# A change to a kernel

A Trainium2 kernel in Tile. Each change is traced through the code before it is run; then its result is given, and at the end why.

## The inputs

From the reference program:

~~~python
D_MODEL = 1024
BATCH = 1
SEQ = 256
DEPTH = 1
DEC_BATCH = 1
DEC_SEQ = 2048
PAST_LEN = 128
GLA_HEADS = 4
GLA_WIDTH = D_MODEL // 2
GLA_DV = GLA_WIDTH // GLA_HEADS
GLA_DK = GLA_DV // 2
GLA_KWIDTH = GLA_HEADS * GLA_DK
GLA_GATE_RANK = 16
GLA_GATE_TAU = 16.0
GLA_CHUNK = 64
SGU_HEADS = 4
SGU_WIDTH = D_MODEL // 4
SGU_HEAD_DIM = SGU_WIDTH // SGU_HEADS
SGU_CHUNK = 128
POOL_WINDOWS = (2, 4, 8, 16)
POOL_GROUPS = len(POOL_WINDOWS)
POOL_WIDTH = D_MODEL // 4
POOL_GROUP_DIM = POOL_WIDTH // POOL_GROUPS
MIX_WIDTH = GLA_WIDTH + SGU_WIDTH + POOL_WIDTH
D_FF = ((8 * D_MODEL // 3 + 127) // 128) * 128
EPS = 1e-6
IN_PARTS = (GLA_KWIDTH, GLA_KWIDTH, GLA_WIDTH, GLA_WIDTH, 2 * GLA_GATE_RANK,
            SGU_WIDTH, SGU_WIDTH, POOL_WIDTH)
IN_WIDTH = sum(IN_PARTS)
IN_SPLITS = tuple(int(s) for s in np.cumsum(IN_PARTS)[:-1])
kernel_name = "hybrid_gla_sgu_pool_encoder"
_first_inputs = setup_inputs
_narrow_inputs = setup_inputs
~~~

The reference program's inputs, by name, type and shape:

~~~text
x_prompt: float32 [1, 256, 1024]
x_sample: float32 [1, 2048, 1024]
norm1_g: float32 [1, 1024]
w_in: float32 [1, 1024, 2336]
gla_gate_w2: float32 [1, 2, 16, 256]
gla_gate_b: float32 [1, 2, 256]
gla_norm_g: float32 [1, 512]
sgu_ln_g: float32 [1, 256]
sgu_ln_b: float32 [1, 256]
sgu_w: float32 [1, 4, 128, 128]
sgu_b: float32 [1, 4, 128]
pool_w: float32 [1, 4, 64, 64]
pool_scale: float32 [1, 256]
w_o: float32 [1, 1024, 1024]
norm2_g: float32 [1, 1024]
w_ffn_in: float32 [1, 1024, 5632]
conv_w: float32 [1, 3, 2816]
conv_b: float32 [1, 2816]
w_ffn_out: float32 [1, 2816, 1024]
norm_f: float32 [1024]
~~~

## The kernel

This version passes the check below. Parts that the changes do not touch are left out, as marked.

~~~python
import heapq
from contextlib import ExitStack
import numpy as np
import concourse.bass as bass
import concourse.tile as tile
from concourse import mybir
from concourse._compat import with_exitstack
F32 = mybir.dt.float32
F32R = mybir.dt.float32r
U8 = mybir.dt.uint8
AF = mybir.ActivationFunctionType
ALU = mybir.AluOpType
PSUM = bass.MemoryType.PSUM
DRAM = bass.MemoryType.DRAM
P = 128
D = 1024
KD = D // P
S_SAMPLE = 2048
S_PROMPT = 256
T = S_SAMPLE + S_PROMPT
NT = T // P
DFF = 2816
NJ = DFF // P
EPS = 1e-6
W1C = 1312
W2C = 1024
NRAW = 4
NAO = 10
NSR = 3
NT1 = 6
NRG = 3
NX = 4
AB = dict(acc=2, sq=1, hh=2, rb=1)
HG = 4
PG = 1
PA = 8
S2 = (8, 2, 1)
FG = (11,3,6,13,5,2)
FF = (3, 2, 4, 3, 1, 0)
GD0 = (2, 2, 2, 5, 2, 2)
GF0 = (1, 1, 1, 2, 1, 1)
GD1 = (2, 2, 2, 2, 2, 2)
GF1 = (1, 1, 1, 2, 1, 1)
HP = (5, 3, 3, 3)
HL = (2, 2)
BM = (12, 9, 1, 6, 3)
MAN = ("DVE", "Activation", "Pool", "SP")
G1 = (0, 512, 896, 1312)
PARTS = (4, 3, 3, 4, 4, 4)
NU = max(PARTS)
CW = 292
C_ID = 0
C_TF = 128
C_TB = 256
C_MF = 384
C_MB = 512
C_CI = 640
C_IW = 642
C_EL = 644
C_ER = 660
C_N = 676
V_G1 = 0
V_SO = 8
V_G2 = 16
V_NF = 24
V_SB = 32
V_CW = 36
V_CB = V_CW + 3 * NJ
V_N = V_CB + NJ
CH = 288
BLOCKS = [
# ... lines 72 to 75 left out
SUPERS = (((13, 3),), ((10, 3),), ((6, 4),), ((2, 4),), ((0, 2), (16, 2)))
EARLY = 2
class Pipe:
    def __init__(self):
        self.pos, self.n, self.heap = 0, 0, []
    def add(self, gen, delay=0):
        self.n += 1
        heapq.heappush(self.heap, (self.pos + delay, self.n, gen))
    def step(self):
        at, n, gen = heapq.heappop(self.heap)
        try:
            d = next(gen)
        except StopIteration:
            return
        heapq.heappush(self.heap, (max(at, self.pos) + d, n, gen))
    def tick(self):
        self.pos += 1
        while self.heap and self.heap[0][0] <= self.pos:
            self.step()
    def flush(self):
        while self.heap:
            self.step()
@with_exitstack
def trunk(ctx: ExitStack, tc: tile.TileContext, xT, wa, wb, gw2, gb, rows, wsT, plw, wo, w1, w2, vec, cst, yT):
    nc = tc.nc
    V, SC, GP, TE, SY = nc.vector, nc.scalar, nc.gpsimd, nc.tensor, nc.sync
    const = ctx.enter_context(tc.tile_pool(name="const", bufs=1))
    rawp = ctx.enter_context(tc.tile_pool(name="rawp", bufs=NRAW, side="right"))
    psp = ctx.enter_context(tc.tile_pool(name="psp", bufs=1, space=PSUM))
    dr = ctx.enter_context(tc.tile_pool(name="dr", bufs=1, space=DRAM))
    ctx.enter_context(tc.manual_schedule(engines={mybir.EngineType.PE}))
    def ps(name):
        return psp.tile([P, 512], F32, tag="ps", name=name, bufs=5)
    def pmt(name):
        return psp.tile([P, 512], F32, tag="pm", name=name, bufs=3)
    def rawt(name):
        return rawp.tile([P, 1024], F32, tag="raw", name=name)
    d_q = [dr.tile([P, 512], F32, name=f"dq{i}") for i in range(NT)]
    d_o = [dr.tile([P, 512], F32, name=f"do{i}") for i in range(NT)]
    d_e = [dr.tile([P, 512], F32, name=f"de{i}") for i in range(NT)]
    d_c = [dr.tile([P, 2, 2, P], F32, name=f"dc{i}") for i in range(NT)]
    d_w = [dr.tile([P, KD, P], F32, name=f"dw{c}") for c in range(KD)]
    tiles_of = [[i for s, n in runs for i in range(s, s + n)] for runs in SUPERS]
    d_x = [dr.tile([P, KD, len(ts) * P], F32, name=f"dx{u}") for u, ts in enumerate(tiles_of)]
    d_h = [dr.tile([P, KD, len(ts) * P], F32, name=f"dh{u}") for u, ts in enumerate(tiles_of[:EARLY])]
    d_b = {(b, kk): dr.tile([P, 7, CW], F32, name=f"db{b}_{kk}") for b in range(1, len(BLOCKS)) for kk in range(4)}
    cs = const.tile([P, C_N], F32, name="cs")
    vc = const.tile([P, V_N], F32, name="vc")
    ident = cs[:, C_ID:C_ID + P]
    tri = const.tile([P, 2, P], F32R, name="tri")
    cin = const.tile([P, 2], F32R, name="cin")
    msk = const.tile([P, 2, P], U8, name="msk")
    ones = const.tile([P, P], F32, name="ones")
    V.memset(ones, 1.0)
    mhalf = const.tile([P, 8], F32, name="mhalf")
    V.memset(mhalf, -0.5)
    rr = const.tile([P, NT], F32, name="rr")
    rh = const.tile([P, NT], F32, name="rh")
    cc = const.tile([P, NT, 4], F32, name="cc")
    r2 = const.tile([P, NT], F32, name="r2")
    def split(hi, lo, src, scale=None, eng=None):
        if scale is None:
            SC.activation(hi, src, AF.Copy)
            (eng or V).tensor_tensor(out=lo, in0=src, in1=hi.bitcast(F32), op=ALU.subtract)
        else:
            SC.activation(hi, src, AF.Copy, scale=scale)
            V.scalar_tensor_tensor(out=lo, in0=src, scalar=scale, in1=hi.bitcast(F32),
                                   op0=ALU.mult, op1=ALU.subtract)
    def mm3(out, lh, ll, rhs_h, rhs_l, first, last):
        TE.matmul(out, lh, rhs_h, start=first, stop=False)
        TE.matmul(out, lh, rhs_l, start=False, stop=False)
        TE.matmul(out, ll, rhs_h, start=False, stop=last)
    h4 = lambda t_: t_.rearrange("p (h d) -> p h d", h=4)
    v4 = lambda t_: t_.rearrange("p (h e d) -> p h e d", h=4, e=2)
    pipe, hpipe, opipe, hjobs = Pipe(), Pipe(), Pipe(), []
    SC.preload_act_table_set("natural_log_exp_and_others")
    pre = {}
    def pool(name, bufs, side=None):
        return tc.alloc_tile_pool(name=name, bufs=bufs, side=side, reuse_waits="tile")
    xpool = pool("xpool", 2)
    if True:
# ... lines 157 to 160 left out
        wh = [wp.tile([P, 2, W1C], F32R, name=f"wk{k}") for k in range(KD)]
        XW = 16 + P
        PAD = 8
        xs, post = {}, {}
        def load1(i):
            xt = xpool.tile([P, KD, P], F32, tag="xt", name="xt")
            SY.dma_start(out=xt, in_=xT[i])
            xs[i] = [xt]
        def prep1(i):
            xt = xs[i][0]
            xh = xpool.tile([P, KD, P], F32R, tag="xh", name="xh")
            xl = xpool.tile([P, KD, P], F32R, tag="xl", name="xl")
            split(xh, xl, xt)
            sq = sp.tile([P, KD, P], F32, tag="sq", name="sq", bufs=1)
            SC.activation(sq, xt, AF.Square)
            GP.tensor_tensor(out=sq[:, 0:4], in0=sq[:, 0:4], in1=sq[:, 4:8], op=ALU.add)
            GP.tensor_tensor(out=sq[:, 0:2], in0=sq[:, 0:2], in1=sq[:, 2:4], op=ALU.add)
            GP.tensor_tensor(out=sq[:, 0], in0=sq[:, 0], in1=sq[:, 1], op=ALU.add)
            xs[i] = (xh, xl, sq)
        load1(0)
        SY.dma_start(out=vc, in_=vec)
        HW1 = W1C // 2
        for k in range(KD):
# ... lines 184 to 188 left out
            if k == 0:
                prep1(0)
                load1(1)
            if k == 1:
                prep1(1)
        SY.dma_start(out=cs, in_=cst)
        V.tensor_copy(cin, cs[:, C_CI:C_CI + 2])
        V.tensor_copy(tri[:, 0, :], cs[:, C_TF:C_TF + P])
        V.tensor_copy(tri[:, 1, :], cs[:, C_TB:C_TB + P])
        V.tensor_copy(msk[:, 0, :], cs[:, C_MF:C_MF + P])
        V.tensor_copy(msk[:, 1, :], cs[:, C_MB:C_MB + P])
        zr = rawt("zr")[0:98]
        for r in range(3):
            SY.dma_start(out=zr[32 * r:32 * r + 32, 0:512], in_=gw2)
        SY.dma_start(out=zr[96:98, 0:512], in_=gb)
        zw = sp.tile([98, 512], F32R, name="zw", bufs=1)
        SC.activation(zw, zr[:, 0:512], AF.Copy)
        V.tensor_tensor(out=zw[32:64], in0=zr[32:64, 0:512], in1=zw[32:64].bitcast(F32), op=ALU.subtract)
        zl = sp.tile([98, 512], F32R, tag="qd", name="zl", bufs=1)
        V.tensor_tensor(out=zl[96:98], in0=zr[96:98, 0:512], in1=zw[96:98].bitcast(F32), op=ALU.subtract)
        SY.dma_start(out=zw[97:98].bitcast(F32), in_=zl[97:98].bitcast(F32))
        pw = sp.tile([P, 2, P], F32, name="pw", bufs=1)
        SY.dma_start(out=pw, in_=plw)
        NZ = 2
        af = [sp.tile([P, 512], F32, name=f"af{i}", bufs=1) for i in range(NZ)]
        ab = [sp.tile([P, 512], F32, name=f"ab{i}", bufs=1) for i in range(NZ)]
        for t_ in af + ab:
            GP.memset(t_, 0.0)
        lrs = [sp.tile([98, P], F32R, name=f"lrs{i}", bufs=1) for i in range(NZ)]
        for t_ in lrs:
            GP.memset(t_[96:98].bitcast(F32), 1.0)
        def stat1(i):
            pss = ps("pss")
            TE.matmul(pss[:, 0:1], xs[i][2][:, 0], ones[:, 0:1], start=True, stop=True)
            ms = sp.tile([P, 1], F32, tag="ms", name="ms")
            V.tensor_scalar(out=ms, in0=pss[:, 0:1], scalar1=1.0 / D, scalar2=EPS, op0=ALU.mult, op1=ALU.add)
            GP.tensor_tensor(out=rr[:, i:i + 1], in0=ms, in1=mhalf[:, 0:1], op=ALU.pow)
            GP.tensor_scalar(out=rh[:, i:i + 1], in0=rr[:, i:i + 1], scalar1=0.5, scalar2=None, op0=ALU.mult)
        def evac1(i, p1, pm, g):
            c0, c1 = G1[g], G1[g + 1]
            SC.activation(p1[:, c0:c1], pm[g][:, 0:c1 - c0], AF.Copy, scale=rr[:, i:i + 1])
        def main1(tiles):
            p1 = {i: sp.tile([P, W1C], F32, tag="p1", name="p1", bufs=3) for i in tiles}
            pm = {i: [(ps if n else pmt)(f"pm{g}") for g in range(3)] for n, i in enumerate(tiles)}
            def mm(i, k, g):
                xh, xl, _ = xs[i]
                c0, c1 = G1[g], G1[g + 1]
                mm3(pm[i][g][:, 0:c1 - c0], xh[:, k], xl[:, k], wh[k][:, 0, c0:c1], wh[k][:, 1, c0:c1], k == 0, k == KD - 1)
                pipe.tick()
            if tiles[0] in (0, NT - 1):
                for k in range(KD):
                    for i in tiles:
                        for g in (2, 0, 1):
                            mm(i, k, g)
                    if k == 4:
                        for i in tiles:
                            stat1(i)
                for n, i in enumerate(tiles):
                    for g in (2, 0, 1):
                        evac1(i, p1[i], pm[i], g)
                    pipe.add(post1(i, p1[i]), 2 + 8 * n)
            else:
                i, = tiles
                for g in (2, 0, 1):
                    for k in range(KD):
                        mm(i, k, g)
                        if g == 2 and k == 2:
                            stat1(i)
                    evac1(i, p1[i], pm[i], g)
                    if g == 2:
                        pipe.add(post1(i, p1[i]), 10 if i == 2 else 3)
        state = {}
        def post1(i, p1):
            first_of = i in (0, 16)
            last_of = i in (15, 17)
            qv = p1[:, 0:256].rearrange("p (h e d) -> p h e d", h=4, e=1)
            kv = p1[:, 256:512].rearrange("p (h e d) -> p h e d", h=4, e=1)
            vv = p1[:, 512:1024].rearrange("p (h d) -> p h d", h=4)
            lr3 = sp.tile([P, 3, 32], F32, tag="lr3", name="lr3", bufs=1)
            V.tensor_copy(lr3, p1[:, 1024:1056].rearrange("p (e r) -> p e r", e=1).to_broadcast([P, 3, 32]))
            pt = ps("plr")
            TE.transpose(pt[0:96, 0:P], lr3.rearrange("p e r -> p (e r)"), ident)
            for b in range(2):
                TE.transpose(pt[:, (b + 1) * P:(b + 2) * P], p1[:, 1056 + b * P:1056 + (b + 1) * P], ident)
            ls = lrs[i % NZ]
            SC.activation(ls[0:96], pt[0:96, 0:P], AF.Copy)
            V.tensor_tensor(out=ls[64:96], in0=pt[64:96, 0:P], in1=ls[64:96].bitcast(F32), op=ALU.subtract)
            xp = sp.tile([P, 2, 2 * PAD + P], F32, tag="xp", name="xp", bufs=3)
# ... lines 277 to 279 left out
            yield 4
            pz = ps("pz")
            TE.matmul(pz, ls, zw, start=True, stop=True)
            e1 = sp.tile([P, 512], F32, tag="e1", name="e1", bufs=1)
            SC.activation(e1, pz, AF.Abs)
            SC.activation(e1, e1, AF.Exp, scale=-1.0)
            SC.activation(e1, e1, AF.Ln, bias=1.0)
            la = sp.tile([P, 512], F32, tag="la", name="la", bufs=1)
            V.scalar_tensor_tensor(out=la, in0=pz, scalar=0.0, in1=e1, op0=ALU.min, op1=ALU.subtract)
            lah = sp.tile([P, 512], F32R, tag="lah", name="lah", bufs=1)
            lal = sp.tile([P, 512], F32R, tag="lal", name="lal", bufs=1)
            split(lah, lal, la)
            yield 9
            pg = ps("pg")
            pgv = v4(pg)
            for e in range(2):
                for n, lx in enumerate((lah, lal)):
                    TE.matmul(pgv[:, :, e], tri[:, e], v4(lx)[:, :, e], start=(n == 0), stop=(n == 1),
                              skip_group_check=True)
            pd = ps("pd")
            for h in range(4):
                for n, lx in enumerate((lah, lal)):
                    TE.matmul(pd[:, 2 * h:2 * h + 2], lx[:, h * P:(h + 1) * P], cin, start=(n == 0), stop=(n == 1))
            qd = sp.tile([P, 512], F32, tag="qd", name="qd", bufs=1)
            kd = sp.tile([P, 512], F32, tag="kd", name="kd", bufs=1)
            SC.activation(qd, pg, AF.Exp)
            SC.activation(kd, pg, AF.Exp, scale=-1.0)
            ee = sp.tile([P, 4, 2], F32, tag="ee", name="ee")
            SC.activation(ee, pd[:, 0:8].rearrange("p (h c) -> p h c", h=4), AF.Exp)
            for e in range(2):
                V.scalar_tensor_tensor(out=v4(qd)[:, :, e], in0=qv[:, :, 0], scalar=0.125, in1=v4(qd)[:, :, e],
                                       op0=ALU.mult, op1=ALU.mult)
            V.tensor_tensor(out=v4(kd), in0=kv.to_broadcast([P, 4, 2, 64]), in1=v4(kd), op=ALU.mult)
            if not first_of:
                V.tensor_tensor(out=cc[:, i - 1], in0=state["ee"][:, :, 1], in1=ee[:, :, 0], op=ALU.mult)
            state["ee"] = ee
            yield 6
            ptq, ptk = ps("ptq"), ps("ptk")
            for h in range(4):
                TE.transpose(ptq[:, h * P:(h + 1) * P], qd[:, h * P:(h + 1) * P], ident)
            for h in range(4):
                TE.transpose(ptk[:, h * P:(h + 1) * P], kd[:, h * P:(h + 1) * P], ident)
            qT = sp.tile([P, 512], F32, tag="qT", name="qT")
            kT = sp.tile([P, 512], F32, tag="kT", name="kT", bufs=1)
            SC.activation(qT, ptq, AF.Copy)
            V.tensor_copy(kT, ptk)
            GP.dma_start(out=d_q[i], in_=qT)
            pu = ps("pu")
            for h in range(4):
                TE.matmul(pu[:, h * P:(h + 1) * P], kd[:, h * P:(h + 1) * P], vv[:, h], start=True, stop=True)
            nx = None
            if not last_of:
                nx = sp.tile([P, 512], F32, tag="sx", name="sx")
# ... lines 333 to 351 left out
            at = sp.tile([P, 512], F32, tag="at", name="at", bufs=1)
# ... lines 353 to 357 left out
            os_ = sp.tile([P, 512], F32, tag="os", name="os", bufs=1)
# ... lines 359 to 362 left out
        def pools(i, xp):
            if i in (0, 16):
                GP.memset(xp[:, :, 0:PAD], 0.0)
            else:
                pv_ = state["xp"]
                GP.tensor_copy(xp[:, :, 0:PAD], pv_[:, :, P:P + PAD])
                GP.tensor_copy(pv_[:, :, PAD + P:2 * PAD + P], xp[:, :, PAD:2 * PAD])
                yield from pool_tile(i - 1, pv_, i - 1 in (0, 16), False)
            state["xp"] = xp
            if i in (15, 17):
                GP.memset(xp[:, :, PAD + P:2 * PAD + P], 0.0)
                yield from pool_tile(i, xp, False, True)
        def pool_tile(i, xp, first, last):
            W = 2 * PAD + P
            s2 = sp.tile([P, 2, W], F32, tag="s2", name="s2", bufs=1)
            s4 = sp.tile([P, 2, W], F32, tag="s4", name="s4", bufs=1)
            s8 = sp.tile([P, W], F32, tag="s8", name="s8", bufs=1)
            s16 = sp.tile([P, W], F32, tag="s16", name="s16", bufs=1)
# ... lines 381 to 385 left out
            dd = sp.tile([P, 2, P], F32, tag="dd", name="dd", bufs=1)
# ... lines 387 to 398 left out
            co = sp.tile([P, 2, 2, P], F32R, tag="co", name="co", bufs=1)
            split(co[:, 0], co[:, 1], dd)
            GP.dma_start(out=d_c[i], in_=co.bitcast(F32))
        def wo_prep(c):
# ... lines 403 to 408 left out
            yield 8
            pf = ps("pf")
            for b in range(2):
                TE.matmul(pf[:, b * P:(b + 1) * P], pw[:, b], rv[:, 6 + b], start=True, stop=True)
            SC.activation(raw[:, 6 * P:8 * P], pf[:, 0:2 * P], AF.Copy)
            GP.dma_start(out=d_w[c], in_=rv)
        for i in range(NT):
# ... lines 416 to 419 left out
            if 2 <= i < 2 + KD:
                pipe.add(wo_prep(i - 2), 1)
            if i >= 12 and len(pre) < NRAW:
                k = len(pre)
                pre[k] = rawt("rawb")
                SY.dma_start(out=pre[k], in_=wb[k])
            if i == 0:
                main1([0, 1])
            elif i > 1:
                main1([i])
        w1p.release()
    if True:
        w2p = pool("s2w", 1)
        wp = w2p
        s2p = pool("s2", 2)
        sp2 = s2p
        wh = [wp.tile([P, 2, W2C], F32R, name=f"vk{k}") for k in range(KD)]
        ws = wp.tile([P, 4, P], F32, name="ws")
        rw = wp.tile([P, 512], F32, name="rw")
        xs, ld = {}, {}
        ready = pipe.pos + 34
        def hold(d):
            return max(d, ready - pipe.pos)
        def load2(i):
            xt = xpool.tile([P, KD, P], F32, tag="xt", name="xt2")
            SY.dma_start(out=xt, in_=xT[i])
            first_of, last_of = i in (0, 16), i in (15, 17)
            sl = sp2.tile([P, 512], F32, tag="sl", name="sl", bufs=3)
            if last_of:
                GP.memset(sl[64:128], 0.0)
            else:
                SY.dma_start(out=sl[64:128], in_=d_e[i][64:128])
            if first_of:
                GP.memset(sl[0:64], 0.0)
            else:
                SY.dma_start(out=sl[0:64], in_=d_e[i - 1][0:64])
            qT = sp2.tile([P, 512], F32, tag="qT", name="qT2")
            SY.dma_start(out=qT, in_=d_q[i])
            oi = sp2.tile([P, 512], F32, tag="oi", name="oi")
            SY.dma_start(out=oi, in_=d_o[i])
            xh = xpool.tile([P, KD, P], F32R, tag="xh", name="xh2")
            xl = xpool.tile([P, KD, P], F32R, tag="xl", name="xl2")
            xs[i] = (xh, xl)
            ld[i] = (sl, qT, oi)
            yield S2[0]
            SC.activation(xh, xt, AF.Copy)
            yield S2[1]
            V.tensor_tensor(out=xl, in0=xt, in1=xh.bitcast(F32), op=ALU.subtract)
            yield S2[2]
            if not last_of:
                pv_ = ld[i + 1][0]
                for h in range(4):
                    V.scalar_tensor_tensor(out=sl[64:128, h * P:(h + 1) * P], in0=pv_[64:128, h * P:(h + 1) * P],
                                           scalar=cc[64:128, i, h:h + 1], in1=sl[64:128, h * P:(h + 1) * P],
                                           op0=ALU.mult, op1=ALU.add)
        def gla2(i, box):
# ... lines 476 to 482 left out
            sq = sp2.tile([P, 512], F32, tag="sq", name="sq2", bufs=1)
            SC.activation(sq, oi, AF.Square)
            yield 1
            so = sp2.tile([P, 4], F32, tag="so", name="so")
# ... lines 487 to 493 left out
        def sgu2(i, pm, get, t0):
            uv = sp2.tile([P, 512], F32, tag="uv", name="uv")
            SC.activation(uv, pm, AF.Gelu_apprx_tanh, scale=rr[:, i:i + 1])
            yield 1
            bs = sp2.tile([P, 8], F32, tag="bs", name="bs")
            V.bn_stats(out=bs[:, 0:6], in_=uv[:, 256:512])
            mv = sp2.tile([P, 2], F32, tag="mv", name="mv")
# ... lines 501 to 505 left out
            vn = sp2.tile([P, 256], F32, tag="vn", name="vn")
# ... lines 507 to 529 left out
        def gate2(i, pm, box, get, t0):
            oi = ld[i][2]
            th = sp2.tile([P, 512], F32, tag="th", name="th")
            SC.activation(th, pm, AF.Tanh, scale=rh[:, i:i + 1])
            yield 1
            V.scalar_tensor_tensor(out=th, in0=th, scalar=1.0, in1=pm, op0=ALU.add, op1=ALU.mult)
            yield 1
            so = box["so"]
            for h in range(4):
                V.scalar_tensor_tensor(out=th[:, h * P:(h + 1) * P], in0=oi[:, h * P:(h + 1) * P],
                                       scalar=so[:, h:h + 1], in1=th[:, h * P:(h + 1) * P], op0=ALU.mult, op1=ALU.mult)
            yield hold(4)
            mh, ml = get()
            pt = ps("ptg")
            for b in range(4):
                TE.transpose(pt[:, b * P:(b + 1) * P], th[:, b * P:(b + 1) * P], ident)
            yield 1
            hi, src = mh[:, 0:4, t0:t0 + P], pt.rearrange("p (b t) -> p b t", t=P)
            SC.activation(hi, src, AF.Copy)
            yield 1
            V.tensor_tensor(out=ml[:, 0:4, t0:t0 + P], in0=src, in1=hi.bitcast(F32), op=ALU.subtract)
        def pool2(i, get, t0):
            mh, ml = get()
            SY.dma_start(out=mh[:, 6:8, t0:t0 + P].bitcast(F32), in_=d_c[i][:, 0])
            SY.dma_start(out=ml[:, 6:8, t0:t0 + P].bitcast(F32), in_=d_c[i][:, 1])
            return
            yield
        def main2(i, n, get, t0):
            xh, xl = xs[i]
            box = {}
            pipe.add(gla2(i, box), 2)
            pm = [pmt(f"qm{g}") for g in range(2)]
            def mm(k, g):
                mm3(pm[g], xh[:, k], xl[:, k], wh[k][:, 0, g * 512:(g + 1) * 512], wh[k][:, 1, g * 512:(g + 1) * 512],
                    k == 0, k == KD - 1)
                hpipe.tick()
                pipe.tick()
            if n == 0:
                for k in range(KD):
                    for g in (1, 0):
                        if g and k + 3 < KD:
                            w2prep(k + 3)
                        mm(k, g)
                pipe.add(sgu2(i, pm[1], get, t0))
            else:
                for k in range(KD):
                    mm(k, 1)
                pipe.add(sgu2(i, pm[1], get, t0))
                for k in range(KD):
                    mm(k, 0)
            pipe.add(gate2(i, pm[0], box, get, t0))
            pipe.add(pool2(i, get, t0), hold(6))
        def wo_load(u, c, a):
            if u == len(SUPERS) - 1:
                rv = box2["acc"].tile([P, 4, P], F32, tag="wr", name="wr", bufs=2)
            else:
                if a == 0:
                    wx["raw", c] = rawt("rawo").rearrange("p (k n) -> p k n", k=KD)
                rv = wx["raw", c][:, 4 * a:4 * a + 4]
            wx["raw", c, a] = rv
            SY.dma_start(out=rv, in_=d_w[c][:, 4 * a:4 * a + 4])
        def wo_split(c, a):
            if a == 0:
                wx["h"] = box2["o"].tile([P, KD, P], F32R, tag="oh", name="oh")
                wx["l"] = box2["o"].tile([P, KD, P], F32R, tag="ol", name="ol")
            split(wx["h"][:, 4 * a:4 * a + 4], wx["l"][:, 4 * a:4 * a + 4], wx.pop(("raw", c, a)))
        def xr_load(u, c):
            xr = box2["o"].tile([P, 4, P], F32, tag="xr", name="xr")
            o = 0
            for s, m in SUPERS[u]:
                SY.dma_start(out=xr[:, o:o + m], in_=xT[s:s + m, :, c].rearrange("i p t -> p i t"))
                o += m
            return xr
        def stat2(u, acc, alloc):
            pn = ps("pn2")
            for q in range(len(tiles_of[u])):
                o = q % 2 * P
                TE.matmul(pn[:, q:q + 1], acc[q // 2][:, o:o + P], ones[:, 0:1], start=True, stop=True)
            yield 1
            o = 0
# ... lines 610 to 647 left out
        def store(dst, src):
            SY.dma_start(out=dst, in_=src)
            return
            yield
        wx = {}
        def look(u):
            return 1 if u == len(SUPERS) - 1 else 3
        def ahead2(u):
            for c in range(look(u)):
                for a in range(2):
                    wo_load(u, c, a)
            wx[0] = xr_load(u, 0)
            yield 8
            for a in range(2):
                wo_split(0, a)
                wo_load(u, look(u), a)
                yield 2
        def out2(u, get, between=None):
            mh, ml = get()
            n = len(tiles_of[u]) * P
            width = 256
            alloc = atmp if between else lambda name: box2["acc"].tile([P, 256], F32, tag=name, name=name, bufs=AB[name])
            acc = [alloc("acc") for _ in range(0, n, width)]
            def sums(c, xf):
                for a, o in zip(acc, range(0, n, width)):
                    w = min(width, n - o)
                    sq = alloc("sq") if c else a
                    SC.activation(sq[:, 0:w], xf[:, o:o + w], AF.Square)
                    yield 1
                    if c:
                        V.tensor_tensor(out=a[:, 0:w], in0=a[:, 0:w], in1=sq[:, 0:w], op=ALU.add)
            for c in range(KD):
                oh, ol, xr = wx.pop("h"), wx.pop("l"), wx.pop(c)
                pw_ = pmt("pw")
                for k in range(KD):
                    mm3(pw_[:, 0:n], oh[:, k], ol[:, k], mh[:, k, 0:n], ml[:, k, 0:n], k == 0, k == KD - 1)
                    if c + 1 < KD and k in (2, 4):
                        wo_split(c + 1, k // 2 - 1)
                        if c + 1 + look(u) < KD:
                            wo_load(u, c + 1 + look(u), k // 2 - 1)
                    if c + 1 < KD and k == 6:
                        wx[c + 1] = xr_load(u, c + 1)
                    opipe.tick()
                    (pipe if between else hpipe).tick()
                xf = xr.rearrange("p a t -> p (a t)")[:, 0:n]
                V.tensor_tensor(out=xf, in0=pw_[:, 0:n], in1=xf, op=ALU.add)
                if c + 1 < KD:
                    opipe.add(store(d_x[u][:, c], xf), 1)
                    opipe.add(sums(c, xf), 2)
                else:
                    SY.dma_start(out=d_x[u][:, c], in_=xf)
                    for _ in sums(c, xf):
                        pass
            pipe.add(stat2(u, acc, alloc), 8)
        box2 = {}
        def order_of(runs):
            return [t for s, m in runs for t in reversed(range(s, s + m))]
        def getter(s):
            def get():
                if "o" not in box2:
                    s1p.release()
                    box2["acc"] = pool("accp", 2, "right")
                    box2["o"] = pool("s2o", 2, "right")
                if s not in box2:
                    box2[s] = tuple(box2["o"].tile([P, KD, 512], F32R, tag=f"m{a}", name=f"m{a}", bufs=1) for a in "hl")
                return box2[s]
            return get
        seq = [(u, t) for u, ts in enumerate(tiles_of) for runs in (SUPERS[u],) for t in order_of(runs)]
        def wbload(k):
            pre[k] = rawt("rawb")
            SY.dma_start(out=pre[k], in_=wb[k])
        def w2prep(k):
            for cols in ((slice(512, 1024), slice(0, 512)) if k == 0 else (slice(0, 1024),)):
                split(wh[k][:, 0, cols], wh[k][:, 1, cols], pre[k][:, cols], vc[:, V_G1 + k:V_G1 + k + 1])
            if k + NRAW < KD:
                wbload(k + NRAW)
        for _ in load2(seq[0][1]):
            pass
        for k in range(3):
            w2prep(k)
        SY.dma_start(out=ws, in_=wsT)
        SY.dma_start(out=rw, in_=rows.partition_broadcast(P))
        due = None
        for n, (u, i) in enumerate(seq):
            if n == 0 or seq[n - 1][0] != u:
                get = getter(u)
            if n == 1:
                ctx.enter_context(tc.manual_schedule(engines={getattr(mybir.EngineType, e) for e in MAN}))
            if n + 1 < len(seq):
                pipe.add(load2(seq[n + 1][1]))
            if due is not None:
                pipe.add(ahead2(due[0]), hold(3))
            main2(i, n, get, tiles_of[u].index(i) * P)
            if due is not None:
                out2(*due)
                due = None
            if n + 1 == len(seq) or seq[n + 1][0] != u:
                due = (u, get)
        pipe.flush()
        for _ in ahead2(due[0]):
            pass
        pipe.flush()
        s2p.release()
        w2p.release()
        xpool.release()
    if True:
        fb = pool("fb", 1)
        ft = pool("ft", 1)
        fa = pool("fa", 1)
        def tmp(name):
            return fu.tile([P, CW], F32, tag="t", name=name, bufs=NT1)
        def xtmp(name):
            return ft.tile([P, 2, CW], F32, tag="x", name=name, bufs=NX)
        def atmp(name):
            if name in ("acc", "rb"):
                return ft.tile([P, CW], F32, tag="ac", name=name, bufs=2)
            return ft.tile([P, CW], F32, tag="sq", name=name, bufs=2)
        def begin(gen):
            pipe.add(gen, next(gen))
        def cols_of(segs):
            col, out = 0, []
            for (base, S, s0, n) in segs:
                out.append((col, base, S, s0 - 1, s0 + n + 1))
                col += n + 2
            return col, out
        def load_cols(dst, segs, ks, src):
            for (col, base, S, lo, hi) in cols_of(segs)[1]:
                if lo < 0:
                    zero(dst[:, :, col:col + 1])
                if hi > S:
                    zero(dst[:, :, col + hi - 1 - lo:col + hi - lo])
                for u, runs in enumerate(SUPERS):
                    o = base
                    for s, m in runs:
# ... lines 782 to 786 left out
        def zero(ap):
            GP.memset(ap, 0.0)
        def width_of(blk):
            return max(cols_of(segs)[0] for segs in blk)
        def load_pair(blk, q, kk, src):
            w, segs = width_of(blk), blk[q]
            t = xtmp("xs")
            n = cols_of(segs)[0]
            if n < w:
                zero(t[:, :, n:w])
            load_cols(t, segs, slice(kk, kk + 5, 4), src)
            return t[:, :, 0:w]
        BP = dict(B11=(0, 0), B21=(0, 1), T3=(1, 0), B22=(1, 1), T1=(2, 0), T2=(2, 1), T4=(3, 0))
        PAIRS = ((0, V), (2, V), (1, GP), (3, GP))
        def btiles():
            return [fb.tile([P, 2, 2 if p < 3 else 1, 4, CW], F32R, tag=f"B{p}", name=f"B{p}") for p in range(4)]
        def hprep(blk, box):
            w = box["w"] = width_of(blk)
            B = box["B"] = btiles()
# ... lines 806 to 809 left out
            def put(n, kk, src, eng=None):
                p, e = BP[n]
                split(B[p][:, 0, e, kk, 0:w], B[p][:, 1, e, kk, 0:w], src, eng=eng)
# ... lines 813 to 878 left out
        def bload(bi, box):
            w = box["w"] = width_of(BLOCKS[bi])
            B = box["B"] = btiles()
            got = {}
            def load(kk, p):
                m = 2 if p < 3 else 1
                got[kk, p] = xtmp("b")[:, 0:m, 0:w]
                SY.dma_start(out=got[kk, p], in_=d_b[bi, kk][:, 2 * p:2 * p + m, 0:w])
# ... lines 887 to 901 left out
        def loadw1(i):
            j = i % NJ
            ra, ru = rawt("rawa").rearrange("p (k n) -> p k n", k=KD), rawt("rawu").rearrange("p (k n) -> p k n", k=KD)
            SY.dma_start(out=ra, in_=w1[j][:, 0])
            SY.dma_start(out=ru, in_=w1[j][:, 1])
            rw1[i] = ra, ru
        def comb(out, a, b, o):
            if out is None:
                out = fa.tile([P, 4, P], F32, tag="sr", name="sr", bufs=NSR)
            GP.tensor_tensor(out=out, in0=a, in1=b, op=o)
            return out
        def operands():
            total = len(BLOCKS) * NJ
            def s1_of(i):
                ru = rw1[i][1]
                return comb(None, ru[:, 0:4], ru[:, 4:8], ALU.add)
            s1 = s1_of(0)
            s2 = comb(None, s1, rw1[0][0][:, 0:4], ALU.subtract)
            for i in range(total):
                ra, ru = rw1.pop(i)
                A = fw[i] = {}
                def op(n, src, eng=None):
                    A[n] = fa.tile([P, 2, 4, P], F32R, tag="ao", name=n, bufs=NAO)
                    split(A[n][:, 0], A[n][:, 1], src, eng=eng)
# ... lines 926 to 948 left out
        def astep(n=1):
            for _ in range(n):
                next(ops, None)
        def lead(n, d):
            for _ in range(n):
                astep()
                yield d
        def ffn1(i, j, box, us):
# ... lines 957 to 973 left out
            def add(out, a, b):
                V.tensor_tensor(out=out, in0=a, in1=b, op=ALU.add)
            cw = lambda e: vc[:, V_CW + e * NJ + j:V_CW + e * NJ + j + 1]
            out = us[j] = {}
            def gate(q, a, up, d):
# ... lines 979 to 989 left out
                uh = fu.tile([P, CW - 2], F32R, tag="uh", name="uh", bufs=2 * NU + 2)
                ul = fu.tile([P, CW - 2], F32R, tag="ul", name="ul", bufs=2 * NU + 2)
# ... lines 992 to 1015 left out
        def loadw2(job):
            j0, n, c, t = job
            gr[job] = fu.tile([P, NU, P], F32, tag="rg", name="rg", bufs=NRG)[:, 0:n]
            SY.dma_start(out=gr[job], in_=w2[c][:, j0:j0 + n])
        def prepw2(job):
            rv, n = gr.pop(job), job[1]
            gh = fu.tile([P, NU, P], F32R, tag="gh", name="gh", bufs=2)
            gl = fu.tile([P, NU, P], F32R, tag="gl", name="gl", bufs=2)
            gw[job] = gh, gl
            SC.activation(gh[:, 0:n], rv, AF.Copy)
            yield 2
            V.tensor_tensor(out=gl[:, 0:n], in0=rv, in1=gh[:, 0:n].bitcast(F32), op=ALU.subtract)
        def before(jobs):
            yield 1
            loadw2(jobs[0])
            loadw2(jobs[1])
            yield 12
            begin(prepw2(jobs[0]))
            yield 5
            begin(prepw2(jobs[1]))
            yield 2
            loadw2(jobs[2])
            loadw2(jobs[3])
        def sqadd(acc, src, no, g=None):
            if acc[1]:
                s = atmp("sq")[:, 0:no]
                SC.activation(s, src, AF.Square)
                yield 2
                (GP if g is None else V).tensor_tensor(out=acc[0], in0=acc[0], in1=s, op=ALU.add)
            else:
                SC.activation(acc[0], src, AF.Square)
                acc[1] = True
            if g is not None:
                SC.activation(src, src, AF.Copy, scale=g)
        def ffn2(jobs, t, sel, xs, us, no, accs=None, scaled=False):
            j0, n, c, _ = jobs[t]
            gh, gl = gw.pop(jobs[t])
            at = 0
            for q in sel:
                x2 = xs[q]
                py = (ps if q else pmt)("py")
                for k in range(n):
                    uh, ul = us[j0 + k][q]
                    mm3(py[:, 0:no], gh[:, k], gl[:, k], uh[:, 0:no], ul[:, 0:no], k == 0, k == n - 1)
                    if at == 0 and 1 <= t and t + 1 < len(jobs):
                        begin(prepw2(jobs[t + 1]))
                    if at == 2 and 1 <= t and t + 3 < len(jobs):
                        loadw2(jobs[t + 3])
                    at += 1
                    pipe.tick()
                    bpipe.tick()
                V.tensor_tensor(out=x2[:, c, 1:1 + no], in0=py[:, 0:no], in1=x2[:, c, 1:1 + no], op=ALU.add)
                if accs and not (scaled and q == 0 and c == KD - 1):
                    g = vc[:, V_NF + c:V_NF + c + 1] if scaled and q == 0 else None
                    pipe.add(sqadd(accs[q], x2[:, c, 1:1 + no], no, g), 3 if len(sel) > 1 else 1)
        def load2f(segs, q, w):
            x2 = fu.tile([P, KD, CW], F32, tag=f"x2{q}", name="x2")
            n = cols_of(segs)[0]
            if n < w:
                zero(x2[:, :, n:w])
            load_cols(x2, segs, slice(0, KD), d_x)
            return x2
        def finish(blk, q, xs, no, acc, gaps, nxt=None):
            x2 = xs[q]
            yield gaps[0]
            starts = starts_of(no)
            pn = ps("pn")
            nb = len(starts)
            for b, c0 in enumerate(starts):
                TE.matmul(pn[:, b:b + 1], acc[:, c0:c0 + P], ones[:, 0:1], start=True, stop=True)
            yield gaps[1]
            r = ft.tile([P, 4], F32, tag="rt", name="rt", bufs=2)
            V.tensor_scalar(out=r[:, 0:nb], in0=pn[:, 0:nb], scalar1=1.0 / D, scalar2=EPS, op0=ALU.mult, op1=ALU.add)
            GP.tensor_tensor(out=r[:, 0:nb], in0=r[:, 0:nb], in1=mhalf[:, 0:nb], op=ALU.pow)
            yield gaps[2]
            dg = acc
            for b, c0 in enumerate(starts):
                n = min(P, no - b * P)
                SC.activation(dg[:, b * P:b * P + n], ident[:, P - n:P], AF.Copy, scale=r[:, b:b + 1])
            yield gaps[3]
            pr = ps("pr")
            TE.matmul(pr[:, 0:no], ones, dg[:, 0:no], start=True, stop=True)
            SC.activation(acc, pr[:, 0:no], AF.Copy)
            pr = acc
            for k in range(KD):
                yield gaps[4]
                V.scalar_tensor_tensor(out=x2[:, k, 1:1 + no], in0=x2[:, k, 1:1 + no], scalar=vc[:, V_NF + k:V_NF + k + 1],
                                       in1=pr[:, 0:no], op0=ALU.mult, op1=ALU.mult)
                if k % 4 == 3:
                    yield gaps[5]
                    for (col, base, S, lo, hi) in cols_of(blk[q])[1]:
                        SY.dma_start(out=yT[:, k - 3:k + 1, base + lo + 1:base + hi - 1], in_=x2[:, k - 3:k + 1, col + 1:col + hi - lo - 1])
            if nxt is not None:
                yield 8
                nxt()
        def starts_of(no):
            return list(range(0, no - P + 1, P)) + [no - P]
        def last_norm(blk, q, xs, no, acc):
# ... lines 1114 to 1120 left out
            for b, c0 in enumerate(starts):
                TE.matmul(pn[:, b:b + 1], acc[:, c0:c0 + P], ones[:, 0:1], start=True, stop=True)
            r = ft.tile([P, 4], F32, tag="rt", name="rt", bufs=2)
            V.tensor_scalar(out=r[:, 0:nb], in0=pn[:, 0:nb], scalar1=1.0 / D, scalar2=EPS, op0=ALU.mult, op1=ALU.add)
            for b, c0 in enumerate(starts):
                TE.matmul(pm[:, b:b + 1], sq[:, c0:c0 + P], ones[:, 0:1], start=True, stop=True)
            SC.activation(col(k), col(k), AF.Copy, scale=vc[:, V_NF + k:V_NF + k + 1])
            V.scalar_tensor_tensor(out=r[:, 0:nb], in0=pm[:, 0:nb], scalar=1.0 / D, in1=r[:, 0:nb], op0=ALU.mult, op1=ALU.add)
            GP.tensor_tensor(out=r[:, 0:nb], in0=r[:, 0:nb], in1=mhalf[:, 0:nb], op=ALU.pow)
            for b, c0 in enumerate(starts):
                n = min(P, no - b * P)
                o, i, sc = dg[:, b * P:b * P + n], ident[:, P - n:P], r[:, b:b + 1]
                if b % 2:
                    SC.activation(o, i, AF.Copy, scale=sc)
                else:
                    V.tensor_scalar(out=o, in0=i, scalar1=sc, scalar2=None, op0=ALU.mult)
            TE.matmul(pr, ones, dg, start=True, stop=True)
            SC.activation(sq, pr, AF.Copy)
            for ks, eng, src, dma in (((0, 1), V, pr, SY), ((2, 3), V, pr, SY), ((6, 7), GP, sq, SC), ((4, 5), V, pr, SY)):
                for k in ks:
                    eng.tensor_tensor(out=col(k), in0=col(k), in1=src, op=ALU.mult)
                for (c, base, S, lo, hi) in cols_of(blk[q])[1]:
                    dma.dma_start(out=yT[:, ks[0]:ks[-1] + 1, base + lo + 1:base + hi - 1], in_=x2[:, ks[0]:ks[-1] + 1, c + 1:c + hi - lo - 1])
        starts = [sum(PARTS[:q]) for q in range(len(PARTS))]
        box = {"wait": 8}
        loadw1(0)
        loadw1(1)
        pipe.add(hprep(BLOCKS[0], box), 1)
        pipe.add(lead(NAO - 1, 5), 8)
        hpipe.flush()
        bpipe = Pipe()
        out2(*due, between=pipe)
        box2["o"].release()
        box2["acc"].release()
        fu = pool("fu", 1)
        xs = {q: load2f(segs, q, box["w"]) for q, segs in enumerate(BLOCKS[0])}
        for bi, blk in enumerate(BLOCKS):
            final = bi == len(BLOCKS) - 1
            us = {}
            todo = list(range(NJ))
            no = box["w"] - 2
            nbox = {"wait": 34}
            for q, n in enumerate(PARTS):
                j0 = starts[q]
                lastq = q == len(PARTS) - 1
                sels = [(c, (0, 1)) for c in range(KD)]
                if lastq and final:
                    sels = [(c, (0, 1)) for c in range(2)] + [(c, (e,)) for e in (1, 0) for c in range(2, KD)]
                jobs = [(j0, n, c, t) for t, (c, _) in enumerate(sels)]
                while todo and todo[0] < min(j0 + n + 1, NJ):
                    j = todo.pop(0)
                    if j == NJ - 1 and not final:
                        pipe.add(bload(bi + 1, nbox))
                    if j == min(j0 + n, NJ - 1):
                        pipe.add(before(jobs))
                    ffn1(bi * NJ + j, j, box, us)
                if q == 1 and not final:
                    bpipe.add(bmake(bi + 1))
                accs = [[atmp("acc")[:, 0:no], False] for _ in range(2)] if lastq else None
                if lastq:
                    bpipe.flush()
                for t, (c, sel) in enumerate(sels):
                    ffn2(jobs, t, sel if t or not lastq else (1, 0), xs, us, no, accs, final)
                    if lastq and final and c == KD - 1 and sel == (1,):
                        pipe.add(finish(blk, 1, xs, no, accs[1][0], FF))
            if final:
                pipe.flush()
                last_norm(blk, 0, xs, no, accs[0][0])
            else:
                nx = {}
                for q in range(2):
                    def nxt(q=q, nx=nx, segs=BLOCKS[bi + 1][q], w=nbox["w"]):
                        nx[q] = load2f(segs, q, w)
                    pipe.add(finish(blk, q, xs, no, accs[q][0], FG, nxt), 2 + 32 * q)
                xs, box = nx, nbox
        for p_ in (fu, fa, ft, fb):
            p_.release()
def _consts():
# ... lines 1199 to 1205 left out
    c[:, C_MB:C_MB + P] = s >= i
    c[:, C_CI:C_CI + 2] = (t[:, None] // 64 == np.arange(2)[None]) / 16.0
    win = np.array([[2, 8], [4, 16]])
    for half in range(2):
# ... lines 1210 to 1220 left out
def kernel(**inputs):
# ... lines 1222 to 1255 left out
    args = [nc.dram_tensor(f"in_{n}", a.shape, mybir.dt.from_np(a.dtype), kind="ExternalInput").ap() for n, a in arrays.items()]
    y = nc.dram_tensor("out_y", (P, KD, T), F32, kind="ExternalOutput").ap()
# ... lines 1258 to 1265 left out
~~~

## The check

Each version is built for the chip and then run in the instruction-level simulator with its race detector on. The run must end, and the outputs must be finite and agree with the reference within bounds. A version can fail by a data race, a semaphore race, a deadlock, NaN or inf, wrong values, a read of memory that it has not written, or a refusal by the build. The simulator fills memory that was never written with NaN and refuses most reads of bytes that still belong to an earlier tile. Tile gives a tile its slot at its first write; tiles of one tag take their slots in the order in which the code first writes them, while other ready work may be reordered; a deadlock over slots is found when the kernel is built.

## Change 1, to the kernel above

~~~diff
--- before.py
+++ after.py
@@ -33,6 +33,7 @@
 AB = dict(acc=2, sq=1, hh=2, rb=1)
 HG = 4
 PG = 1
+TX = (3, 3, 6, 3)
 PA = 8
 S2 = (8, 2, 1)
 FG = (11,3,6,13,5,2)
@@ -123,7 +124,6 @@
     vc = const.tile([P, V_N], F32, name="vc")
     ident = cs[:, C_ID:C_ID + P]
     tri = const.tile([P, 2, P], F32R, name="tri")
-    cin = const.tile([P, 2], F32R, name="cin")
     msk = const.tile([P, 2, P], U8, name="msk")
     ones = const.tile([P, P], F32, name="ones")
     V.memset(ones, 1.0)
@@ -192,7 +192,6 @@
             if k == 1:
                 prep1(1)
         SY.dma_start(out=cs, in_=cst)
-        V.tensor_copy(cin, cs[:, C_CI:C_CI + 2])
         V.tensor_copy(tri[:, 0, :], cs[:, C_TF:C_TF + P])
         V.tensor_copy(tri[:, 1, :], cs[:, C_TB:C_TB + P])
         V.tensor_copy(msk[:, 0, :], cs[:, C_MF:C_MF + P])
@@ -298,8 +297,7 @@
                               skip_group_check=True)
             pd = ps("pd")
             for h in range(4):
-                for n, lx in enumerate((lah, lal)):
-                    TE.matmul(pd[:, 2 * h:2 * h + 2], lx[:, h * P:(h + 1) * P], cin, start=(n == 0), stop=(n == 1))
+                TE.matmul(pd[:, 2 * h:2 * h + 2], la[:, h * P:(h + 1) * P], cs[:, C_CI:C_CI + 2], start=True, stop=True)
             qd = sp.tile([P, 512], F32, tag="qd", name="qd", bufs=1)
             kd = sp.tile([P, 512], F32, tag="kd", name="kd", bufs=1)
             SC.activation(qd, pg, AF.Exp)
@@ -662,7 +660,7 @@
                 wo_split(0, a)
                 wo_load(u, look(u), a)
                 yield 2
-        def out2(u, get, between=None):
+        def out2(u, get, between=None, begun=None):
             mh, ml = get()
             n = len(tiles_of[u]) * P
             width = 256
@@ -678,9 +676,11 @@
                         V.tensor_tensor(out=a[:, 0:w], in0=a[:, 0:w], in1=sq[:, 0:w], op=ALU.add)
             for c in range(KD):
                 oh, ol, xr = wx.pop("h"), wx.pop("l"), wx.pop(c)
-                pw_ = pmt("pw")
+                pw_ = pmt("pw") if c or not begun else begun
                 for k in range(KD):
-                    mm3(pw_[:, 0:n], oh[:, k], ol[:, k], mh[:, k, 0:n], ml[:, k, 0:n], k == 0, k == KD - 1)
+                    if c or not begun or k < 4:
+                        mm3(pw_[:, 0:n], oh[:, k], ol[:, k], mh[:, k, 0:n], ml[:, k, 0:n], k == 0 and (c > 0 or not begun),
+                            k == (3 if begun and not c else KD - 1))
                     if c + 1 < KD and k in (2, 4):
                         wo_split(c + 1, k // 2 - 1)
                         if c + 1 + look(u) < KD:
@@ -737,15 +737,21 @@
                 pipe.add(load2(seq[n + 1][1]))
             if due is not None:
                 pipe.add(ahead2(due[0]), hold(3))
+            if n + 1 == len(seq):
+                pipe.add(ahead2(u), 4)
             main2(i, n, get, tiles_of[u].index(i) * P)
             if due is not None:
                 out2(*due)
                 due = None
             if n + 1 == len(seq) or seq[n + 1][0] != u:
                 due = (u, get)
-        pipe.flush()
-        for _ in ahead2(due[0]):
-            pass
+        begun = pmt("pw")
+        mh, ml = get()
+        w = len(tiles_of[due[0]]) * P
+        for k, ticks in zip((6, 7, 4, 5), TX):
+            for _ in range(ticks):
+                pipe.tick()
+            mm3(begun[:, 0:w], wx["h"][:, k], wx["l"][:, k], mh[:, k, 0:w], ml[:, k, 0:w], k == 6, False)
         pipe.flush()
         s2p.release()
         w2p.release()
@@ -1149,7 +1155,7 @@
         pipe.add(lead(NAO - 1, 5), 8)
         hpipe.flush()
         bpipe = Pipe()
-        out2(*due, between=pipe)
+        out2(*due, between=pipe, begun=begun)
         box2["o"].release()
         box2["acc"].release()
         fu = pool("fu", 1)
~~~

### Trace

1. The diff, in order.
 - `TX = (3, 3, 6, 3)`: a new tick list.
 - `cin` (const, F32R [128,2]) and its copy are removed.
 - `pd`: eight F32R matmuls become four F32 ones, reading `la` and `cs[:, C_CI:C_CI + 2]`. This lengthens the life of `la` (tag "la", bufs=1).
 - `out2` gains `begun`. For c == 0 it uses that PSUM tile (tag "pm", bufs=3), runs only k 0..3, with no start and a stop at k == 3.
 - The sequence loop adds `ahead2(u)` at the last tile with delay 4 (tags "wr", "oh", "ol", "xr").
 - After the loop, four `mm3` for k = 6, 7, 4, 5 are written between ticks, reading `wx["h"]`, `wx["l"]`, `mh`, `ml`. The old `ahead2` run after a flush is gone.
 - The last `out2` call passes `begun`.

2. Operands of `pd`. Stationary `la[:, h*P:(h+1)*P]` is F32 [128,128], moving is F32 [128,2], and both are in SBUF. The output is columns 2h..2h+1 of one PSUM bank. Dtypes match on both sides, as in the fp32 `pu` matmuls. Each head is a group of one matmul with `start=True`. The Trainium skill's PSUM page says `first_mm` clears bits and not data, so earlier heads keep their values. `cs` is filled by `SY.dma_start(out=cs, in_=cst)`, which stands where the copy into `cin` stood, before any `post1`. Whether an omitted line still names `cin` cannot be seen; the printed lines have no other use.

3. Does the longer life of `la` close a cycle? Let p be the position when the first two `post1` are added. `post1(0)` runs its parts at p+2, p+6, p+15, and `post1(1)` at p+10, p+14, p+23. So `la(1)` is written in the code at p+14, before `pd(0)` at p+15. The V write of `la(1)` waits for `pd(0)`. PE order is pz(1), pg(0), pd(0); pg(0) and pd(0) need only `lah(0)`, `lal(0)`, `la(0)`, all made earlier. pz(1) holds one "ps" bank meanwhile; pg and pd take two of the remaining four, since pz(0) is released by `la(0)`. V is not in manual order in this phase (`engines={mybir.EngineType.PE}`), and `lah` with bufs=1 already has the same shape of wait. Tile 2 has part two at p+22 against `post1(1)` part three at p+23: the same pattern. From tile 3 on, the parts come in order. No cycle.

4. The early `ahead2(u)`. `SUPERS[4]` is ((0,2),(16,2)), so `order_of` gives tiles 1, 0, 17, 16, and the last tile is i = 16. `due` was cleared after tile 1, so no other `ahead2` is live. `look(4)` is 1. Within the 16 ticks of the last `main2`:
 - tick 4: `wo_load` of (0,0) and (0,1) into the two "wr" slots, and `wx[0]`;
 - tick 12: `wo_split(0,0)`, then `wo_load(1,0)`;
 - tick 14: `wo_split(0,1)`, then `wo_load(1,1)`.
 
 Each reload follows the split that frees its slot. `box2` holds "o" and "acc" since earlier supers called `get()`. So `wx["h"]` and `wx["l"]` are whole at the end of `main2`, and they are still present for the pop in `out2`.

5. Accumulation in `begun`. k = 6 has `first=True`; 7, 4, 5 have False; `out2` adds k = 0..3 with `k == 0 and (c > 0 or not begun)` false and stop at 3. All eight k appear once. The tile owns its bank, so no other group clears its bits. Slots: qm0 and qm1 of the last tile take two of three "pm" slots, `begun` the third. In the printed lines that third slot is released by the previous tile's `sgu2` or `gate2`, due long before. Nothing breaks here.

6. Who writes `mh[:, 6]` before the k = 6 matmul? The writer is `pool2`: `SY.dma_start(out=mh[:, 6:8, t0:t0 + P].bitcast(F32), in_=d_c[i][:, 0])`, and likewise for `ml`. For i = 16, `tiles_of[4]` is [0, 1, 16, 17], so the index is 2 and t0 = 256. `pool2` owns columns 256..383 of both blocks 6 and 7.

7. When does that `pool2` run? `main2` ends with `pipe.add(pool2(i, get, t0), hold(6))`. `hold(d)` is `max(d, ready - pipe.pos)`. `ready` was set 34 ticks after phase 2 began, while the last tile comes hundreds of ticks later, so the delay is 6. With q the position at the end of `main2`, the heap entry is at q+6. `tick` steps only entries with `heap[0][0] <= self.pos`. No `out2` follows to add ticks, because `due` was None.

8. The new loop: `zip((6, 7, 4, 5), TX)`.
 - First trip: three ticks, position q+3, then `mm3` with k = 6 over `mh[:, 6, 0:w]` and `ml[:, 6, 0:w]`, where w = 4·128 = 512.
 - Second trip: position q+6; `pool2(16)` is stepped in that tick, then k = 7 reads whole rows.
 - Third and fourth: q+12 and q+15, for blocks 4 and 5. Their writer is in the partly omitted `sgu2`, so these cannot be settled.
 
 The k = 6 read thus stands in the code before the only write of columns 256..383. The former `pipe.flush()` ahead of the first matmul is what used to cover this.

9. Could something else have filled those columns? `box2[s]` is a fresh pair for each super, tag `m{a}` with `bufs=1`. Tiles 1, 0 and 17 fill t0 = 128, 0 and 384. Columns 256..383 of this tile have no earlier writer in block 6. The slot is the one super 3 used; `SUPERS[3]` is ((2, 4),) with 512 columns, so the bytes still hold that super's block.

10. Does Tile reorder the read behind the write? PE is in manual order, and dependencies follow the order of the code: the later DMA is held until the matmul has read, not the reverse. It is no race, since the accesses are ordered, only the wrong way. No cycle either: the DMA waits on the k = 6 matmul, which waits on earlier writes.

11. Forecast. One fault is certain on every schedule: the k = 6 matmuls read `mh` and `ml` columns 256..383 three ticks before `pool2(16)` writes them, so they read bytes that still belong to super 3's tile. The simulator refuses such a read. If it let it through, stale finite values would give wrong sums, a weaker second possibility. The `la`, `ahead2` and accumulation changes hold on the printed lines.

Verdict before the run: it reads memory that it has not written, or goes out of bounds (chance of passing: 4 in 100).

### Result

The version read memory that it had not written, or went out of bounds.

~~~text
RuntimeError: Attempt to read data for sbuf tensor mh_7536 (id: 986) accessed memory that's potentially conflicting with
  - mh_6689 (line 712, id: 884)
~~~

## Trying a fix

Steps 6 to 9 found it: `mh_7536` is the last super's `mh`, `mh_6689` (line 712) the tile whose slot it took. The repair must put `pool2(16)`, due at q+6, before k = 6. Blocks 4 and 5 get more ticks because part of `sgu2` is left out.

~~~diff
--- before.py
+++ after.py
@@ -34,5 +34,5 @@
 HG = 4
 PG = 1
-TX = (3, 3, 6, 3)
+TX = (6, 0, 24, 3)
 PA = 8
 S2 = (8, 2, 1)
~~~

The sixth tick steps `pool2(16)`, so both of its DMAs precede k = 6 and k = 7 in the code. `gate2(16)` ends by q+8. Blocks 4 and 5 are now read at q+30 and q+33, which should cover the omitted yields of `sgu2`. No tile or PSUM slot is added. The remaining risk is a left-out line that still names `cin`, a longer `sgu2`, or a fault elsewhere in the change that the first refusal hid. Chance of passing: 84 in 100.

The patched version passed the check.

The run confirms, in the simulator and not on a chip, that the patch cures the fault: `pool2(16)` now comes before k = 6. The 24 ticks before block 4 rest on a guess at left-out lines of `sgu2`, and no run shows them needed. "`gate2(16)` ends by q+8" is wrong: its last write is at q+9. By the printed code, `hold(3)` in place of `hold(6)` would also put `pool2(16)` before k = 6 with the first `TX` (not run); a delay of 4 or 5 would not, and blocks 4 and 5 would stay open.

## Why change 1 failed

The rule that decides the case comes from the stated check: most reads of bytes that still belong to an earlier tile are refused, this matmul's among them. Before the change, the emptied `pipe` came ahead of every matmul of the last `out2`, whatever delay a writer had.

A chip would be harmed too (not run): by the code, `out2` skips k = 6 for c == 0, so the stale columns would stay in the sum of that block.

The trace in hindsight. The forecast was right, and steps 6 to 9 decided it. One reason in step 7 is off: an `out2` called without `between` ticks `opipe` and `hpipe`, not `pipe`, so it could not have brought `pool2(16)` forward even if `due` had been set. Step 8 left blocks 4 and 5 open, and they stay open at q+12 and q+15: the failing run stopped too early, and the patched version reads them only at q+30 and q+33. The patched version keeps the early `ahead2(u)`, the F32 `pd` product, the longer life of `la` and the split accumulation in `begun`, so its pass supports steps 2 to 5 in the simulator. It also settles the doubt in step 2: no left-out line needed `cin`.

To carry over. When matmuls are moved ahead of a `pipe.flush()`, compute for each block the tick at which every column of its operand is written, the last tile's delayed writers included, and compare it with the tick of the read.
